# A change to a kernel

A Trainium2 kernel in Tile for eight cores. Each change is traced through the code before it is run; then its result is given, and at the end why.

## The inputs

From the reference program:

~~~python
D_MODEL = 1024
BATCH = 1
SEQ = 1024
DEPTH = 2
ROPE_THETA = 10000.0
QBLOCK = 128
NORM_EPS = 1e-6
NEG_INF = -1e30
MLA_HEADS = 8
MLA_Q_LORA = 384
MLA_KV_LORA = 256
MLA_NOPE = 64
MLA_ROPE = 32
MLA_V = 64
SWA_HEADS = 8
SWA_KV_HEADS = 2
SWA_HD = 64
SWA_WINDOW = 128
DIFF_HEADS = 4
DIFF_HD = 64
FOX_HEADS = 8
FOX_HD = 64
FORGET_BIAS_MEAN = 3.0
EVEN_WIDTH = MLA_HEADS * MLA_V + SWA_HEADS * SWA_HD
ODD_WIDTH = DIFF_HEADS * 2 * DIFF_HD + FOX_HEADS * FOX_HD
EVEN_SPLITS = [MLA_Q_LORA, MLA_KV_LORA, MLA_ROPE, SWA_HEADS * SWA_HD,
               SWA_KV_HEADS * SWA_HD, SWA_KV_HEADS * SWA_HD, EVEN_WIDTH]
ODD_SPLITS = [DIFF_HEADS * 2 * DIFF_HD, DIFF_HEADS * 2 * DIFF_HD, DIFF_HEADS * 2 * DIFF_HD,
              FOX_HEADS * FOX_HD, FOX_HEADS * FOX_HD, FOX_HEADS * FOX_HD, FOX_HEADS, ODD_WIDTH]
EVEN_IN = sum(EVEN_SPLITS)
ODD_IN = sum(ODD_SPLITS)
kernel_name = 'hybrid_mla_swa_diff_fox_block'
_drawn_inputs = setup_float32
def setup_float32(seed: int = 0) -> dict:
    key = jax.random.key(0)
    ks = jax.random.split(key, 20)
    n_even = (DEPTH + 1) // 2
    n_odd = DEPTH // 2
    def nrm(k, shape, std):
        return std * jax.random.normal(k, shape, jnp.float32)
    return {
        'x': nrm(ks[0], (BATCH, SEQ, D_MODEL), 1.0),
        'c': nrm(ks[1], (BATCH, D_MODEL), 1.0),
        'w_ada': nrm(ks[2], (DEPTH, D_MODEL, 3 * D_MODEL), 0.5 * D_MODEL ** -0.5),
        'b_ada': nrm(ks[3], (DEPTH, 3 * D_MODEL), 0.01),
        'g_pre': 1.0 + nrm(ks[4], (DEPTH, D_MODEL), 0.02),
        'g_post': 1.0 + nrm(ks[5], (DEPTH, D_MODEL), 0.02),
        'ev_w_in': nrm(ks[6], (n_even, D_MODEL, EVEN_IN), D_MODEL ** -0.5),
        'ev_q_norm': 1.0 + nrm(ks[7], (n_even, MLA_Q_LORA), 0.02),
        'ev_kv_norm': 1.0 + nrm(ks[8], (n_even, MLA_KV_LORA), 0.02),
        'ev_w_uq': nrm(ks[9], (n_even, MLA_Q_LORA, MLA_HEADS * (MLA_NOPE + MLA_ROPE)), MLA_Q_LORA ** -0.5),
        'ev_w_ukv': nrm(ks[10], (n_even, MLA_KV_LORA, MLA_HEADS * (MLA_NOPE + MLA_V)), MLA_KV_LORA ** -0.5),
        'ev_sinks': nrm(ks[11], (n_even, SWA_HEADS), 0.5),
        'ev_w_out': nrm(ks[12], (n_even, EVEN_WIDTH, D_MODEL), EVEN_WIDTH ** -0.5),
        'od_w_in': nrm(ks[13], (n_odd, D_MODEL, ODD_IN), D_MODEL ** -0.5),
        'od_forget_bias': FORGET_BIAS_MEAN + nrm(ks[14], (n_odd, FOX_HEADS), 0.5),
        'od_lambda': nrm(ks[15], (n_odd, 4, DIFF_HD), 0.1),
        'od_subln': 1.0 + nrm(ks[16], (n_odd, 2 * DIFF_HD), 0.02),
        'od_w_out': nrm(ks[17], (n_odd, ODD_WIDTH, D_MODEL), ODD_WIDTH ** -0.5),
    }
def setup_float32(seed=0):
    import zlib
    import numpy as np
    out = dict(_drawn_inputs(seed))
    spreads = {}
    factors = {'b_ada': 3.006,
     'g_pre': 5.278,
     'g_post': 6.526,
     'ev_q_norm': 8.0,
     'ev_kv_norm': 8.0,
     'ev_sinks': 8.0,
     'od_subln': 8.0}
    for name, (base, spread) in spreads.items():
        noise = np.random.default_rng([zlib.crc32(name.encode()), seed]).standard_normal(out[name].shape)
        drawn = base * np.exp(spread * noise) if base else spread * noise
        out[name] = __import__('jax').numpy.asarray(drawn.astype(out[name].dtype))
    for name, factor in factors.items():
        out[name] = (out[name] * factor).astype(out[name].dtype)
    return out
def setup_inputs():
    return {k: jnp.asarray(v).astype(jnp.bfloat16) for k, v in setup_float32(0).items()}
~~~

## The kernel

This version passes the check below. Parts that the changes do not touch are left out, as marked.

~~~python
import math
import numpy as np
import ml_dtypes
from concourse import mybir
import concourse.bass as bass
from concourse.replica_groups import get_cc_xor_peer_info
BF = mybir.dt.bfloat16
F16 = mybir.dt.float16
F32 = mybir.dt.float32
AX = mybir.AxisListType
ALU = mybir.AluOpType
ACTF = mybir.ActivationFunctionType
GROUPS = [list(range(8))]
SEQ = 1024
NEG = -1e30
EPS = 1e-6
LAM_INIT = 0.8 - 0.6 * math.exp(-0.3 * 1)
LOW, MID, TOP = [0, 1, 2, 3], [4, 5], [6, 7]
def input_shard_spec():
    ax = ("core_a", "core_b", "hbm")
    return {
        "w_ada": (None, None, ax),
        "b_ada": (None, ax),
    }
def _rope(dim):
    inv = 1.0 / (10000.0 ** (np.arange(0, dim, 2, dtype=np.float32) / dim))
    ang = np.arange(SEQ, dtype=np.float32)[:, None] * inv[None, :].astype(np.float32)
    c, s = np.cos(ang).astype(np.float32), np.sin(ang).astype(np.float32)
    return np.concatenate([c, c], 1), np.concatenate([-s, s], 1)
# ... lines 30 to 44 left out
HOP = 0.2
class Plan:
    class Slot:
        def __init__(self, kind):
            self.kind, self.users, self.held = kind, [], False
    class Task:
        pass
    def __init__(self, caps, idle=None):
        self.caps, self.idle, self.tasks, self.base = caps, idle, [], 0.0
    def slot(self, kind):
        return Plan.Slot(kind)
    def add(self, eng, dur, fn, deps=(), use=(), at=0.0, bias=0.0):
        t = Plan.Task()
        t.eng, t.dur, t.fn, t.at, t.bias = eng, dur, fn, at, bias
        t.base = self.base
        t.deps = [d for d in deps if d is not None]
        t.use, t.start, t.end, t.succ = list(use), None, None, []
        t.n = len(self.tasks)
        for h in t.use:
            h.users.append(t)
        for d in t.deps:
            d.succ.append(t)
        self.tasks.append(t)
        return t
    def send(self, us, fn, deps, bias=0.0):
        self.links = getattr(self, "links", 0) + 1
        return self.add("L%d" % self.links, us, None, [self.add("POOL", 0.25, fn, deps)], bias=bias)
# ... lines 72 to 117 left out
def kernel(tc, ins, outs):
    nc = tc.nc
    V, A, G, T, S = nc.vector, nc.scalar, nc.gpsimd, nc.tensor, nc.sync
# ... lines 121 to 128 left out
    with tc.sbuf_pool(name="per", bufs=1) as per, tc.sbuf_pool(name="wk", bufs=2) as wk, \
# ... lines 130 to 132 left out
        def P(shape, dt, name, tag=None):
            return per.tile(shape, dt, name=name, tag=tag or name)
        def W(shape, dt, tag, bufs=None):
            return wk.tile(shape, dt, tag=tag, name=tag, **({} if bufs is None else {"bufs": bufs}))
        def pS(shape, dt=F32):
            return psP.tile(shape, dt, tag="b", name="b")
        pT = pO = pF = pS
        mod0 = P([128, 8, 3], F32, "mod0")
        mod1 = P([128, 8, 3], F32, "mod1")
# ... lines 142 to 153 left out
        A.dma_start(out=id8[:], in_=id8_d[:])
# ... lines 155 to 157 left out
        G.dma_start(out=bv[:], in_=ins["b_ada"].rearrange("l (k p) -> (l k) p", p=128))
# ... lines 159 to 177 left out
        w0g = P([128, 8, 1024], BF, "w0g", "T3")
# ... lines 179 to 202 left out
        G.memset(sS[:, :, 320:322], 1.0)
        def rsqrt(ss, n, tag, mul=None):
            width = ss[0].shape[1]
            r = W([128, width], F32, tag)
            t = W([128, width], F32, tag + "t")
            if len(ss) == 2:
                V.scalar_tensor_tensor(t[:], ss[0], n * EPS, ss[1], op0=ALU.add, op1=ALU.add)
            else:
                V.tensor_scalar(t[:], ss[0], n * EPS, None, op0=ALU.add)
            G.tensor_tensor(r[:], t[:], mhalf[:, 0:width], op=ALU.pow)
            if mul:
                G.tensor_scalar(r[:], r[:], mul, None, op0=ALU.mult)
            return r
# ... lines 216 to 220 left out
        with cc_cm as cc:
            sems = list(cc.sems)
            def after(load, trigger):
                tc.add_manual_dep(load.ins, trigger.ins.name,
                                  mybir.DependencyInfo(mybir.DependencyClass.Sync, mybir.DependencyReason.DATA),
                                  reason="exchange before bulk load")
            wps = psW.tile([128, 512], F32, name="wps", tag="w")
            def warm_pe(n):
                for _ in range(n):
                    T.matmul(wps[:], wz[:, 0:128], wz[:], start=True, stop=True)
            mk = P([128, 8], F32, "mk")
            mks = list(range(8))
            def sent():
                c = mks.pop(0)
                G.memset(mk[:, c:c + 1], 0.0)
                return G.memset(mk[:, c:c + 1], 1.0)
            def a2a(dst, src, parts=None):
                sem = sems.pop(0)
                inc = 0
                for p, a, b in parts or [(128, 0, dst.shape[2])]:
                    inc += cc.remote_dma_broadcast_einops(dst[0:p, :, a:b], src[0:p, :, a:b], remote_sem=sem,
                                                          rearrange="R p S f -> S p R f")
                cc.wait_inc(sem, inc, acquire=[dst[:]])
            def allgather(dst, src):
                sem = sems.pop(0)
                inc = cc.remote_dma_broadcast_einops(dst[:], src[:], remote_sem=sem, repeat="R p f -> S p R f")
                cc.wait_inc(sem, inc, acquire=[dst[:]])
# ... lines 248 to 261 left out
            def ada_mm(wa, ps):
                for c in range(3):
                    for k in range(8):
                        T.matmul(ps[:, c, :], wa[:, k, c * 128:(c + 1) * 128], cond[:, k, :],
                                 start=(k == 0), stop=(k == 7))
            def ada_send(l, dst, ps):
                m = P([128, 3], F32, f"modme{l}")
                tmp = W([128, 3], F32, "adat")
                V.tensor_tensor(tmp[:], ps[:, :, 0], bcol[:, 3 * l:3 + 3 * l], op=ALU.add)
                last = V.tensor_tensor(m[:], ps[:, :, 1], tmp[:], op=ALU.add)
                allgather(dst, m)
                return last
            aps = pO([128, 3, 2])
            warm_pe(5)
            ada_mm(wada0, aps)
            jk = W([128, 1024], BF, "junk", bufs=1)
            ssx = W([128, 2], F32, "ssx")
            A.activation(jk[:, 0:512], xo[:, 0:512], ACTF.Square, accum_out=ssx[:, 0:1])
            V.scalar_tensor_tensor(jk[:, 512:1024], xo[:, 512:1024], 1.0, xo[:, 512:1024], op0=ALU.mult, op1=ALU.mult, accum_out=ssx[:, 1:2])
            r0 = rsqrt([ssx[:, 0:1], ssx[:, 1:2]], 1024, "r0")
            bps = pF([128, 6], BF)
            T.transpose(bps[:], bv[:], id8[0:6, 0:6])
            V.tensor_copy(bcol[:], bps[:])
            mod_ready = ada_send(0, mod0, aps)
            wada1 = P([128, 8, 384], BF, "wada1", "wada")
            after(S.dma_start(out=w0[:, :, 384:672], in_=w0d[:, :, 384:672]), sent())
# ... lines 288 to 297 left out
            sx = P([128, 1], F32, "sx")
            V.scalar_tensor_tensor(sx[:], ssx[:, 0:1], 1024 * EPS, ssx[:, 1:2], op0=ALU.add, op1=ALU.add)
            id32 = W([128, 128], F32, "gt", bufs=1)
            V.tensor_scalar(id32[:], ident[:], 32.0, None, op0=ALU.mult)
            gps = pO([128, 32], BF)
            T.transpose(gps[:], gv[:], identB[0:32, 0:32])
            V.tensor_copy(gcol[:], gps[:])
            warm_pe(8)
            dh = W([128, 128], F16, "dh", bufs=1)
            V.tensor_scalar(dh[:], id32[:], r0[:], None, op0=ALU.mult)
            dl = W([128, 128], F16, "dl", bufs=1)
            V.scalar_tensor_tensor(dl[:], id32[:], r0[:], dh[:], op0=ALU.mult, op1=ALU.subtract)
            xT = [pT([128, 4, 128]) for _ in range(2)]
            for k in range(8):
                T.matmul(xT[k // 4][:, k % 4, :], xo[:, k * 128:(k + 1) * 128], dh[:], start=True, stop=False)
                T.matmul(xT[k // 4][:, k % 4, :], xo[:, k * 128:(k + 1) * 128], dl[:], start=False, stop=True)
            nident = P([128, 128], F16, "nident")
            G.tensor_scalar(nident[:], ident[:], -1.0, None, op0=ALU.mult)
            def modulated(l, src, mod):
                modf = mod[:].rearrange("p r c -> p (r c)")
                a = P([128, 8], F32, f"a{l}")
                V.scalar_tensor_tensor(a[:], modf[:, 8:16], 1.0, gcol[:, 8 * l:8 + 8 * l], op0=ALU.add, op1=ALU.mult)
                h = P([128, 8, 128], F16, f"h{l}", "HT")
                for n in range(4):
                    V.tensor_scalar(h[:, n, :], src[0][:, n, :], a[:, n:n + 1], modf[:, n:n + 1], op0=ALU.mult, op1=ALU.add)
                    k = 4 + n
                    A.activation(h[:, k, :], src[1][:, n, :], ACTF.Identity, scale=a[:, k:k + 1], bias=modf[:, k:k + 1])
                return h, modf
            h0, modf0 = modulated(0, xT, mod0)
            KO = [0, 4, 1, 5, 2, 6, 3, 7]
            gpr, mods = {}, {0: modf0}
            def proj(ps, lhs, w, a, b, order=None):
                n = w.shape[1]
                order = order or list(range(n))
                for k in order:
                    T.matmul(ps, lhs[:, k, :], w[:, k, a:b], start=(k == order[0]), stop=(k == order[-1]))
            def rope(out, src, H, D, cos, sin, tag):
                h2 = D // 2
                t1 = W([128, H, D], F32, "r1" + tag, bufs=1)
                t2 = W([128, H, D], F32, "r2" + tag, bufs=1)
                V.tensor_tensor(t2[:, :, 0:h2], src[:, :, h2:D], sin[:, 0:h2].unsqueeze(1).broadcast_to([128, H, h2]), op=ALU.mult)
                V.tensor_tensor(t2[:, :, h2:D], src[:, :, 0:h2], sin[:, h2:D].unsqueeze(1).broadcast_to([128, H, h2]), op=ALU.mult)
                V.tensor_tensor(t1[:], src, cos.unsqueeze(1).broadcast_to([128, H, D]), op=ALU.mult)
                V.tensor_tensor(out, t1[:], t2[:], op=ALU.add)
            def rope16(out, src, H, cos, sin, tag):
                z = W([128, H, 64], F16, "rz" + tag, bufs=2)
                A.activation(z[:], src, ACTF.Identity)
                def rotate():
                    t1 = W([128, H, 64], F16, "r1" + tag, bufs=1)
                    t2 = W([128, H, 64], F16, "r2" + tag, bufs=1)
                    V.tensor_tensor(t2[:, :, 0:32], z[:, :, 32:64], sin[:, 0:32].unsqueeze(1).broadcast_to([128, H, 32]), op=ALU.mult)
                    V.tensor_tensor(t2[:, :, 32:64], z[:, :, 0:32], sin[:, 32:64].unsqueeze(1).broadcast_to([128, H, 32]), op=ALU.mult)
                    V.tensor_tensor(t1[:], z[:], cos.unsqueeze(1).broadcast_to([128, H, 64]), op=ALU.mult)
                    V.tensor_tensor(out, t1[:], t2[:], op=ALU.add)
                return rotate
            cK, sK, cQ, sQ = (trig16[:, i * 64:(i + 1) * 64] for i in range(4))
            c32, s32, cq32, sq32 = (trig[:, i * 32:32 + i * 32] for i in range(4))
            zc = pS([128, 384])
            proj(zc[:], h0, w0, 0, 384, KO)
            zk = pS([128, 288])
            proj(zk[:], h0, w0, 384, 672, KO)
            warm_pe(4)
            ssl = W([128, 2], F32, "ssl")
            jkl = W([128, 1024], BF, "junk", bufs=1)
            A.activation(jkl[:, 0:384], zc[:], ACTF.Square, accum_out=ssl[:, 0:1])
            rq = rsqrt([ssl[:, 0:1]], 384, "rq", 384 ** 0.5)
            A.activation(jkl[:, 0:256], zk[:, 0:256], ACTF.Square, accum_out=ssl[:, 1:2])
            lat = W([128, 640], F16, "lat", bufs=1)
            V.scalar_tensor_tensor(lat[:, 0:384], zc[:], rq[:], latn[:, 0:384], op0=ALU.mult, op1=ALU.mult)
            rkv = rsqrt([ssl[:, 1:2]], 256, "rkv", 16.0)
            krr = W([128, 1, 32], F16, "krr")
            rope(krr[:], zk[:, 256:288].rearrange("p (h d) -> p h d", h=1), 1, 32, c32, s32, "k32")
# ... lines 370 to 397 left out
            def kT_mm(g):
                for h in range(4):
                    for k in range(2):
                        T.matmul(kTp[g][:, h, :], wkv4[:, k, 4 * g + h, 0:64], latT[:, 3 + k, :], start=(k == 0), stop=(k == 1))
# ... lines 402 to 427 left out
            def tiled(pieces):
                tiles = []
                for p in sorted(pieces, key=lambda p: -len(p[2])):
                    for t in tiles:
                        if sum(len(q[2]) for q in t) + len(p[2]) <= 4:
                            t.append(p)
                            break
                    else:
                        tiles.append([p])
                return tiles
            class Att:
                def __init__(self, r, arow, naug, qaug, voff, dv, window, emit):
                    self.r, self.arow, self.naug = r, arow, naug
                    self.qaug, self.voff, self.dv, self.window, self.emit = qaug, voff, dv, window, emit
                    self.se, self.p = {}, {}
                def keys(self, i):
                    return list(range(max(i - 1, 0) if self.window else 0, i + 1))
# ... lines 445 to 455 left out
                        def mm():
                            bx["t"] = t = pS([128, 512])
                            o = 0
                            for i, c, js in tile:
                                w = len(js) * 128
                                T.matmul(t[:, o:o + w], self.r[:, i, 0:128], self.r[:, js[0]:js[-1] + 1, 128:256], start=True, stop=True)
                                o += w
                        def rd():
                            o = 0
                            for i, c, js in tile:
                                w = len(js) * 128
                                src = bx["t"][:, o:o + w]
                                if js[-1] == i:
                                    m1 = 896 if self.window and len(js) == 2 else 640
                                    V.tensor_tensor_reduce(src, src, cb[:, m1 - w:m1], 1.0, NEG,
                                                           op0=ALU.add, op1=ALU.max, accum_out=red[:, i - i0:i - i0 + 1])
                                else:
                                    V.tensor_reduce(red[:, 4 + i - i0:5 + i - i0], src, axis=AX.X, op=ALU.max)
                                o += w
# ... lines 475 to 479 left out
                    def comb():
                        dst = self.qaug[:, i0:i0 + m, 0]
                        if self.window:
                            V.tensor_tensor(dst, red[:, 0:m], sinkf[:].broadcast_to([128, m]), op=ALU.max)
                        elif i0 >= 4:
                            V.tensor_tensor(dst, red[:, 0:m], red[:, 4:4 + m], op=ALU.max)
                        else:
                            V.tensor_copy(dst, red[:, 0:m])
                    return pl.add("DVE", 0.13, comb, done)
                def row(self, pl, blocks, dep):
                    a, b, i0, m = self.arow, self.arow + self.naug, blocks[0], len(blocks)
                    h, bx = pl.slot("ps"), {}
                    def mm():
                        bx["t"] = t = pS([128, 512])
                        for n, i in enumerate(blocks):
                            T.matmul(t[a:b, n * 128:(n + 1) * 128], self.qaug[:, i, :], nident[:], start=True, stop=True)
                    def ev():
                        A.activation(self.r[a:b, i0:i0 + m, 0:128], bx["t"][a:b, 0:m * 128].rearrange("p (m q) -> p m q", m=m), ACTF.Identity)
                    def se():
                        self.se[i0] = W([128, 4], F32, "se", bufs=2)
                        A.activation(self.se[i0][:, 0:m], self.qaug[:, i0:i0 + m, 0], ACTF.Exp, scale=-1.0, bias=sinkf[:])
# ... lines 501 to 510 left out
                        def mm():
                            bx["t"] = t = pS([128, 4, 128])
                            for n, (i, j) in enumerate(part):
                                mask = (n, i != j) in masked
                                T.matmul(t[:, n, :], self.r[:, j, 128:256], self.r[:, i, 0:128], start=True, stop=not mask)
                                if mask:
                                    m1 = 1024 if j == i else 896
                                    T.matmul(t[:, n, :], identB, cb[:, m1:m1 + 128], start=False, stop=True)
                        def ex():
                            bx["p"] = p = W([128, 4, 128], BF, "pe", bufs=7)
                            A.activation(p[:, 0:len(part), :], bx["t"][:, 0:len(part), :], ACTF.Exp)
                            for n, key in enumerate(part):
                                self.p[key] = p[:, n, :]
# ... lines 524 to 534 left out
                    def mm():
                        bx["op"] = op = pS([128, m, dv + 1])
                        for n, i in enumerate(blocks):
                            js = self.keys(i)
                            for j in js:
                                T.matmul(op[:, n, :], self.p[i, j], self.r[:, j, self.voff:self.voff + dv + 1],
                                         start=(j == js[0]), stop=(j == js[-1]))
                    def ev():
                        op = bx["op"]
                        den = op[:, :, dv]
                        if self.window:
                            d = W([128, 4], F32, "den", bufs=4)
                            V.tensor_tensor(d[:, 0:m], den, self.se[i0][:, 0:m], op=ALU.add)
                            den = d[:, 0:m]
                        rec = W([128, 4], F32, "rec", bufs=8)
                        V.reciprocal(rec[:, 0:m], den)
                        V.tensor_tensor(self.emit[:, i0:i0 + m, :], op[:, :, 0:dv],
                                        rec[:, 0:m].unsqueeze(2).broadcast_to([128, m, dv]), op=ALU.mult)
                    t = pl.add("PE", len(ks) * (0.034 if dv < 100 else 0.066), mm, [d[2] for d in mine], [h] + [d[1] for d in mine])
                    return pl.add("DVE", 0.28 + (0.22 if self.window else 0.0) + 0.00105 * m * dv, ev, [t, self.sdep if self.window else None], [h])
                def build(self, pl, groups, deps, step, base=0.0):
                    outs_ = []
                    for n, g in enumerate(groups):
                        pl.base = base + 2.0 * (len(groups) - 1 - n)
                        ex = self.st(pl, g, self.row(pl, g, self.scores(pl, g, deps)))
                        for b in range(0, len(g), step):
                            outs_.append(self.pv(pl, g[b:b + step], ex))
                    pl.base = 0.0
                    return outs_
            def group_T(pl, blocks, emits, deps):
                h, bx = pl.slot("ps"), {}
                def mm():
                    bx["t"] = t = pS([128, len(blocks), 128], F16)
                    for n, src in enumerate(blocks):
                        T.transpose(t[:, n, :], src, ident[:])
                t = pl.add("PE", 0.066 * len(blocks), mm, deps, [h])
                return [pl.add(e, d, lambda f=f: f(bx["t"]), [t], [h]) for e, d, f in emits]
            def project(pl, lhs, w, a, b, deps, at=0.0, parts=4, order=None, shape=None, bias=0.0):
                h, bx = pl.slot("ps"), {}
                ks = order or list(range(w.shape[1]))
                per_ = len(ks) // parts
                def mm(p):
                    if p == 0:
                        bx["z"] = pS(shape or [128, b - a])
                    for k in ks[p * per_:(p + 1) * per_]:
                        T.matmul(bx["z"][:], lhs[:, k, :], w[:, k, a:b], start=(k == ks[0]), stop=(k == ks[-1]))
# ... lines 581 to 583 left out
                return t, h, bx
            def gate(pl, sg, lhs, w, c, deps, at):
                t, h, bx = project(pl, lhs, w, c, c + 512, deps, at)
                hg = pl.slot("gt")
                def th():
                    bx["t"] = W([128, 512], F32, "gt", bufs=1)
                    A.activation(bx["t"][:], bx["z"][:], ACTF.Tanh, scale=0.5)
                t = pl.add("ACT", 0.5, th, [t], [h, hg])
                return pl.add("DVE", 0.62, lambda: V.scalar_tensor_tensor(sg[:, c:c + 512], bx["t"][:], 1.0, bx["z"][:], op0=ALU.add, op1=ALU.mult), [t], [h, hg])
            def gate_row(pl, l, deps):
                gp = P([128, 1024], F16, f"gp{l}", "GP")
                gpr[l] = gp
                bx = {}
                def cols():
                    gc = W([128, 8], F32, "gc")
                    G.tensor_tensor(gc[:], mods[l][:, 16:24], gcol[:, 16 + 8 * l:24 + 8 * l], op=ALU.mult)
                    bx["gb"] = gb = W([128, 8, 128], F16, "gb", bufs=1)
                    G.tensor_scalar(gb[:], gc[:].unsqueeze(2).broadcast_to([128, 8, 128]), 32.0, None, op0=ALU.mult)
                t0 = pl.add("POOL", 2.9, cols, deps)
                out = []
                for b in range(2):
                    h = pl.slot("ps")
                    def mm(b=b):
                        bx[b] = ps = pS([128, 512])
                        for k in range(4):
                            T.matmul(ps[:, k * 128:(k + 1) * 128], bx["gb"][:, 4 * b + k, :], ident[:], start=True, stop=True)
                    t = pl.add("PE", 0.27, mm, [t0], [h])
                    out.append(pl.add("ACT", 0.48, lambda b=b: A.activation(gp[:, b * 512:(b + 1) * 512], bx[b][:], ACTF.Identity), [t], [h]))
                return out
# ... lines 613 to 622 left out
                        def mm(y=y, n=n):
                            if y not in bx:
                                bx[y] = pS([128, 512])
                            for q in range(2):
                                k = c0 + 2 * n + q
                                T.matmul(bx[y][:], ogT[:, k, :], wo[:, k, y * 512:(y + 1) * 512],
                                         start=(first and n == 0 and q == 0), stop=(not first and n == 1 and q == 1))
# ... lines 630 to 634 left out
            osS = P([128, 8, 64], F16, "osS")
            sg0 = P([128, 1024], F16, "sg0", "SG")
            og0 = P([128, 1024], F16, "og0", "OG")
            ogT0 = P([128, 8, 128], F16, "ogT0", "OGT")
            box = {}
            pl = Plan({"ps": 7, "pe": 7, "gt": 1, "s": 4, "t": 3}, warm_pe)
            half = sS[0:64].rearrange("p (b e) f -> p b e f", e=2)
            pl.base = 6.0
            def rope_task(t, h, bx, out, H, c_, s_, tag, src):
                ev = {}
                def a_():
                    ev["rot"] = rope16(out, src(), H, c_, s_, tag)
                t = pl.add("ACT", 0.5 if H == 8 else 0.16, a_, [t], [h])
                return pl.add("DVE", 1.2 if H == 8 else 0.6, lambda: ev["rot"](), [t])
            t, hq, bq = project(pl, h0, w0, 672, 1184, [], parts=1)
            tq_ = rope_task(t, hq, bq, zrq[:], 8, cQ, sQ, "s64", lambda: bq["z"][:].rearrange("p (h d) -> p h d", h=8))
            t, hk, bk = project(pl, h0, w0, 1184, 1440, [], parts=1)
            tk_ = rope_task(t, hk, bk, zrk[:], 2, cK, sK, "k64", lambda: bk["z"][:, 0:128].rearrange("p (h d) -> p h d", h=2))
            done = [pl.add("ACT", 0.48, lambda: box.__setitem__("s_ready", A.activation(
                sS[:, :, 256:320].rearrange("p (g a) d -> p g a d", g=2),
                bk["z"][:, 128:256].rearrange("p (g d) -> p g d", g=2).unsqueeze(2).broadcast_to([128, 2, 4, 64]), ACTF.Identity)), [t], [hk])]
            for g in range(2):
                def q_ev(e, eng, g=g):
                    def run(tp):
                        dst, src = half[:, 2 * g:2 * g + 2, e, 0:128], tp[64 * e:64 * e + 64]
                        box["s_ready"] = A.activation(dst, src, ACTF.Identity)
                    return run
                eng = "ACT"
# ... lines 663 to 667 left out
            def sent_swa():
                a2a(rS, sS, [(64, 0, 256), (128, 256, 322)])
                after(S.dma_start(out=w0g[:, :, 512:1024], in_=w0d[:, :, 1952:2464]), sent())
                S.dma_start(out=wada1[:], in_=ins["w_ada"][1].rearrange("(k p) n -> p k n", p=128))
                S.dma_start(out=wo0[:, 0:4, :], in_=wo0d[:, 0:4, :])
                S.dma_start(out=wo0[:, 4:8, :], in_=wo0d[:, 4:8, :])
            def clear(r_, a, b):
                G.memset(r_[64:128, a:b, 0:256], 0.0)
                if r_ is not rF:
                    G.memset(r_[64:65, a:b, 128:256], 1.0)
                else:
                    G.memset(rF[64:67, a:b, 0:128], -1.0)
                    G.memset(rF[64:65, a:b, 0:128], 0.0)
            t_clear = [pl.add("POOL", 1.5, lambda q=q: clear(rS, q, q + 4), bias=12.0) for q in (0, 4)]
            s_in = pl.send(2.75, sent_swa, done, bias=8.0)
            pl.base = 0.0
            m_in = pl.add("LINK", 3.9, None)
            for r_ in (rD, rF):
                for q in (0, 4):
                    pl.add("POOL", 1.5, lambda r_=r_, q=q: clear(r_, q, q + 4), [s_in])
            mla = Att(rM, 96, 1, qaM, 256, 64, False, osM)
            swa = Att(rS, 64, 1, qaS, 256, 64, True, osS)
            om = mla.build(pl, [LOW, TOP, MID], [m_in], 4, 2.0)
            osw = swa.build(pl, [LOW, MID + TOP], [s_in], 4)
            def sent_m():
                a2a(oM, osM)
                after(S.dma_start(out=w1qk[:, :, 0:512], in_=w1d[:, :, 0:512]), sent())
            def sent_s():
                a2a(oS, osS)
                after(S.dma_start(out=w1qk[:, :, 512:1024], in_=w1d[:, :, 512:1024]), sent())
                for c in range(0, 1024, 512):
                    S.dma_start(out=w1f[:, :, c:c + 512], in_=w1d[:, :, 1536 + c:2048 + c])
                S.dma_start(out=wff[:], in_=w1d[:, :, 3072:3080])
            m_out = pl.send(2.6, sent_m, om)
            sg_ev = []
            for c in (0, 512):
                pl.base = 5.0 if c == 0 else 1.0
                sg_ev.append(gate(pl, sg0, h0, w0g, c, [], 7.5 + c / 110))
            pl.base = 0.0
            s_out = pl.send(2.6, sent_s, osw)
            gate_row(pl, 0, [s_in])
            ha, ba = pl.slot("ps"), {}
            def ada1_mm():
                ba["ps"] = pS([128, 3, 2])
                ada_mm(wada1, ba["ps"])
            t = pl.add("PE", 0.6, ada1_mm, [], [ha], at=17.0, bias=9.0)
            m1, mtmp = P([128, 3], F32, "modme1"), P([128, 3], F32, "adat1")
            def ada1_ev():
                V.tensor_tensor(mtmp[:], ba["ps"][:, :, 0], bcol[:, 3:6], op=ALU.add)
                V.tensor_tensor(m1[:], ba["ps"][:, :, 1], mtmp[:], op=ALU.add)
            t = pl.add("DVE", 0.27, ada1_ev, [t], [ha])
            pl.add("POOL", 1.4, lambda: allgather(mod1, m1), [t])
            def og_task(og, o, sg, c, deps):
                def run():
                    V.scalar_tensor_tensor(og[:, c:c + 256], o[:].rearrange("p h d -> p (h d)")[:, c % 512:c % 512 + 256], 0.5, sg[:, c:c + 256], op0=ALU.mult, op1=ALU.mult)
                return pl.add("DVE", 0.33, run, deps)
            ys = [pl.slot("ps"), pl.slot("ps")], {}
            pl.base = 4.0
            ogs = [og_task(og0, oM, sg0, c, [m_out, sg_ev[0]]) for c in (0, 256)]
            t = out_half(pl, og0, ogT0, wo0, 0, ogs, ys, True, 18.0)
            pl.base = 0.0
            ogs = [og_task(og0, oS, sg0, c, [s_out, sg_ev[1]]) for c in (512, 768)]
            out_half(pl, og0, ogT0, wo0, 4, ogs, ys, False, 21.2, t)
            pl.run()
            w1v = P([128, 8, 1024], BF, "w1v", "T3")
            for c in range(0, 1024, 512):
                S.dma_start(out=w1v[:, :, c:c + 512], in_=w1d[:, :, 1024 + 1536 * (c // 512):1536 + 1536 * (c // 512)])
            y0 = [ys[1][0], ys[1][1]]
            def post_norm(y, gp, mid=None):
                ss = W([128, 2], F32, "sy")
                jk = W([128, 1024], BF, "junk", bufs=1)
                yg = W([128, 1024], F32, "yg", bufs=1)
                a, b = slice(0, 512), slice(512, 1024)
                A.activation(jk[:, a], y[0][:], ACTF.Square, accum_out=ss[:, 0:1])
                V.tensor_tensor(yg[:, a], y[0][:], gp[:, a], op=ALU.mult)
                A.activation(jk[:, b], y[1][:], ACTF.Square, accum_out=ss[:, 1:2])
                if mid:
                    mid(yg)
                r = rsqrt([ss[:, 0:1], ss[:, 1:2]], 1024, "ry")
                V.tensor_tensor(yg[:, b], y[1][:], gp[:, b], op=ALU.mult)
                return yg, r
            A.activation(warm[:], warm[:], ACTF.Ln)
            warm_pe(20)
            sb = W([128, 4], F32, "ss1")
            xh = P([128, 1024], F16, "xh", "OG")
            def cross(yg, b):
                sl = slice(b * 512, (b + 1) * 512)
                V.scalar_tensor_tensor(xh[:, sl], yg[:, sl], 2.0, xo[:, sl], op0=ALU.mult, op1=ALU.mult, accum_out=sb[:, 2 + b:3 + b])
            yg, r = post_norm(y0, gpr[0], lambda yg: cross(yg, 0))
            sD = P([128, 8, 386], F16, "sD", "SA")
            sF = P([128, 8, 324], F16, "sF", "SB")
            G.memset(sD[:, :, 384:386], 1.0)
            G.memset(sF[:, :, 320:324], 1.0)
            w1g = P([128, 8, 1024], BF, "w1g", "T4")
            S.dma_start(out=w1g[:, :, 0:512], in_=w1d[:, :, 3080:3592])
            wo1 = P([128, 8, 1024], BF, "wo1", "T1")
            wo1d = ins["od_w_out"][0].rearrange("(k p) n -> p k n", p=128)
            x1 = P([128, 1024], F32, "x1")
            jk1 = W([128, 1024], BF, "junk", bufs=1)
            cross(yg, 1)
            for b in range(2):
                sl = slice(b * 512, (b + 1) * 512)
                A.activation(jk1[:, sl], yg[:, sl], ACTF.Square, accum_out=sb[:, b:b + 1])
            u_, v_, s1_ = (W([128, 1], F32, "s1" + str(n)) for n in range(3))
            V.scalar_tensor_tensor(u_[:], sb[:, 0:1], sb[:, 1:2], r[:], op0=ALU.add, op1=ALU.mult)
            V.scalar_tensor_tensor(v_[:], sb[:, 2:3], u_[:], sb[:, 3:4], op0=ALU.add, op1=ALU.add)
            V.scalar_tensor_tensor(s1_[:], v_[:], r[:], sx[:], op0=ALU.mult, op1=ALU.add)
            r1 = W([128, 1], F32, "r1n")
            G.tensor_tensor(r1[:], s1_[:], mhalf[:, 0:1], op=ALU.pow)
            r32 = W([128, 1], F32, "r32")
            G.tensor_scalar(r32[:], r1[:], 32.0, None, op0=ALU.mult)
            V.scalar_tensor_tensor(x1[:, 0:512], yg[:, 0:512], r[:], xo[:, 0:512], op0=ALU.mult, op1=ALU.add)
            V.scalar_tensor_tensor(x1[:, 512:1024], yg[:, 512:1024], r[:], xo[:, 512:1024], op0=ALU.mult, op1=ALU.add)
            mods[1] = mod1[:].rearrange("p r c -> p (r c)")
            kaug = P([128, 8, 3], F16, "kaug")
            G.memset(kaug[:], 1.0)
            ones16 = P([128, 128], F16, "ones16")
            G.memset(ones16[:], 1.0)
            econst = P([128, 8], F32, "econst")
            G.memset(econst[:], math.e)
            qaF = P([128, 8, 3], F16, "qaF")
            G.memset(qaF[:], 1.0)
            sublc = P([128, 128], F32, "sublc")
            G.tensor_scalar(sublc[:], subln[:], 0.5 * (1.0 - LAM_INIT) * 128 ** 0.5, None, op0=ALU.mult)
            xhT = [pT([128, 4, 128], F16) for _ in range(2)]
            for b in range(2):
                sl = slice(b * 512, (b + 1) * 512)
                if b == 1:
                    V.tensor_scalar(xh[:, sl], x1[:, sl], r1[:], 32.0, op0=ALU.mult, op1=ALU.mult)
                else:
                    A.activation(xh[:, sl], x1[:, sl], ACTF.Copy, scale=r32[:])
                for k in range(4 * b, 4 * b + 4):
                    T.transpose(xhT[b][:, k % 4, :], xh[:, k * 128:(k + 1) * 128], ident[:])
            h1, modf1 = modulated(1, xhT, mod1)
            pl = Plan({"ps": 7, "pe": 7, "gt": 1, "s": 4, "t": 3}, warm_pe)
            sD2 = sD[0:64].rearrange("p (b e) f -> p b e f", e=2)
            sv4 = sD[:].rearrange("p (h e) f -> p h e f", e=2)
            sF2 = sF[0:64].rearrange("p (b e) f -> p b e f", e=2)
            d_done = []
            def keep(name, x):
                box[name] = x
            for n, (c_, s_) in enumerate(((cQ, sQ), (cK, sK))):
                t, h, bx = project(pl, h1, w1qk, n * 512, (n + 1) * 512, [], order=KO, parts=1)
                zr = W([128, 8, 64], F16, "zr", bufs=2)
                t = rope_task(t, h, bx, zr[:], 8, c_, s_, "s64", lambda bx=bx: bx["z"][:].rearrange("p (h d) -> p h d", h=8))
                for g in range(2):
                    def ev(e, eng, g=g, n=n):
                        def run(tp):
                            dst, src = sD2[:, 2 * g:2 * g + 2, e, n * 128:(n + 1) * 128], tp[64 * e:64 * e + 64]
                            keep("d_ready", A.activation(dst, src, ACTF.Identity)) if eng == "ACT" else V.tensor_copy(dst, src)
                        return run
                    eng = "ACT" if g == 0 else "DVE"
                    d_done += group_T(pl, [zr[:, 4 * g + 2 * b:4 * g + 2 * b + 2, :].rearrange("p h d -> p (h d)") for b in range(2)],
                                      [(eng, 0.27 if g == 0 else 0.2, ev(e, eng)) for e in range(2)], [t])
            t, h, bd = project(pl, h1, w1v, 0, 512, [], parts=1)
            t = pl.add("ACT", 0.48, lambda: A.activation(sv4[:, :, 0, 256:384], bd["z"][:].rearrange("p (h d) -> p h d", h=4), ACTF.Identity), [t], [h])
            d_done.append(pl.add("POOL", 0.55, lambda: G.tensor_copy(sv4[:, :, 1, 256:384], sv4[:, :, 0, 256:384]), [t]))
            def sent_d():
                a2a(rD, sD, [(64, 0, 256), (128, 256, 386)])
                after(S.dma_start(out=w1g[:, :, 512:1024], in_=w1d[:, :, 3592:4104]), sent())
            d_in = pl.send(3.4, sent_d, d_done, bias=10.0)
            f_done = []
            for n in range(2):
                h, bx = pl.slot("ps"), {}
                t = None
                for b in range(4):
                    def mm(b=b, n=n, bx=bx):
                        if b == 0:
                            bx["z"] = pS([128, 4, 128])
                        c0 = n * 512 + b * 128
                        for k in range(8):
                            T.matmul(bx["z"][:, b, :], w1f[:, k, c0:c0 + 128], h1[:, k, :], start=(k == 0), stop=(k == 7))
                    t = pl.add("PE", 0.53, mm, [t], [h])
                for e in range(2):
                    def ev(e=e, n=n, bx=bx):
                        return A.activation(sF2[:, :, e, n * 128:(n + 1) * 128], bx["z"][64 * e:64 * e + 64], ACTF.Copy, scale=0.125 if n == 0 else 1.0)
                    f_done.append(pl.add("ACT", 0.48, lambda ev=ev: keep("f_ready", ev()), [t], [h]))
            t, hf, bf_ = project(pl, h1, wff, 0, 8, [], parts=1, bias=3.0)
            fx, fab, fe, fl, fmn, lf = (P([128, 8], F32, "f" + str(n)) for n in range(6))
            def f_abs():
                V.tensor_tensor(fx[:], bf_["z"][:], fbias[:], op=ALU.add)
                V.scalar_tensor_tensor(fab[:], fx[:], -1.0, fx[:], op0=ALU.mult, op1=ALU.min)
                V.tensor_scalar(fmn[:], fx[:], 0.0, None, op0=ALU.min)
            def f_ln():
                A.activation(fl[:], fe[:], ACTF.Ln, bias=1.0)
                A.activation(warm[:], warm[:], ACTF.Tanh)
            def f_split():
                V.tensor_tensor(lf[:], fmn[:], fl[:], op=ALU.subtract)
                V.tensor_copy(sF[:, :, 322], lf[:])
                V.tensor_tensor(sF[:, :, 323], lf[:], sF[:, :, 322], op=ALU.subtract)
            t = pl.add("DVE", 0.35, f_abs, [t], [hf])
            t = pl.add("POOL", 1.8, lambda: G.tensor_tensor(fe[:], econst[:], fab[:], op=ALU.pow), [t])
            t_ln = t = pl.add("ACT", 1.5, f_ln, [t])
            f_done.append(pl.add("DVE", 0.48, f_split, [t]))
            t, h, bv_ = project(pl, h1, w1v, 512, 1024, [])
            f_done.append(pl.add("ACT", 0.48, lambda: keep("f_ready", A.activation(
                sF[:, :, 256:320], bv_["z"][:].rearrange("p (h d) -> p h d", h=8), ACTF.Identity)), [t], [h]))
            def sent_f():
                a2a(rF, sF, [(64, 0, 256), (128, 256, 324)])
                m = sent()
                for k in range(0, 8, 4):
                    after(S.dma_start(out=wo1[:, k:k + 4, :], in_=wo1d[:, k:k + 4, :]), m)
            f_in = pl.send(3.1, sent_f, f_done + [pl.tasks[d_in.n - 1]])
            hs, bs = pl.slot("ps"), {}
            def fs_mm():
                bs["f"] = fps = pS([128, 8])
                for n in range(2):
                    T.matmul(fps[:], upper[:], rF[:, :, 322 + n], start=(n == 0), stop=False)
                for i in range(7):
                    for n in range(2):
                        T.matmul(fps[:, i + 1:8], ones16[:], rF[:, i, 322 + n:323 + n].broadcast_to([128, 7 - i]), start=False, stop=(i == 6 and n == 1))
            def fs_ev():
                V.tensor_copy(kaug[:, :, 1], bs["f"][:])
                V.tensor_tensor(kaug[:, :, 2], bs["f"][:], kaug[:, :, 1], op=ALU.subtract)
            t = pl.add("PE", 0.4, fs_mm, [f_in], [hs])
            t = pl.add("DVE", 0.28, fs_ev, [t], [hs])
            k_in = []
            for b in range(2):
                h = pl.slot("ps")
                def fr_mm(b=b):
                    bs[b] = kap = pS([128, 4, 128])
                    for j in range(4):
                        T.matmul(kap[64:67, j, :], kaug[:, 4 * b + j, :], ident[:], start=True, stop=True)
                t2 = pl.add("PE", 0.27, fr_mm, [t], [h])
                k_in.append(pl.add("ACT", 0.48, lambda b=b: A.activation(rF[64:67, 4 * b:4 * b + 4, 128:256], bs[b][64:67], ACTF.Identity), [t2], [h]))
            osD = P([128, 8, 128], F16, "osD")
            osF = P([128, 8, 64], F16, "osF")
# ... lines 895 to 901 left out
            fox = Att(rF, 64, 3, qaF, 256, 64, False, osF)
            odn = dif.build(pl, [LOW, TOP, MID], [d_in, t_ln], 2, 4.0)
            ofx = fox.build(pl, [LOW, TOP, MID], [f_in] + k_in, 4)
            d_out = pl.send(2.9, lambda: a2a(oD, osD), odn, bias=2.0)
            sg_ev = [gate(pl, sg1, h1, w1g, c, [d_in], a_) for c, a_ in ((0, 9.0), (512, 14.5))]
            gate_row(pl, 1, [])
            def lam_a():
                bs["lt"] = lt = W([128, 2, 64], F32, "lt", bufs=1)
                lp4 = lamp[:].rearrange("p (a b d) -> p a b d", a=2, b=2)
                V.tensor_tensor(lt[:], lp4[:, :, 0, :], lp4[:, :, 1, :], op=ALU.mult)
                bs["ls"] = ls = W([128, 2], F32, "ls")
                V.tensor_reduce(ls[:], lt[:], axis=AX.X, op=ALU.add)
            def lam_b():
                bs["le"] = le = W([128, 2], F32, "le")
                A.activation(le[:], bs["ls"][:], ACTF.Exp)
# ... lines 917 to 919 left out
            t_sgd = pl.add("POOL", 1.2, lambda: G.tensor_tensor(
                sgd[:], sg1[:, 0:512].rearrange("p (h d) -> p h d", h=4), sublc[:].unsqueeze(1).broadcast_to([128, 4, 128]), op=ALU.mult), [sg_ev[0]])
            def d_combine():
                o4 = oD[:].rearrange("p (h e) f -> p h e f", e=2)
                bs["od"] = od = W([128, 4, 128], F32, "od", bufs=1)
                V.scalar_tensor_tensor(od[:], o4[:, :, 1, :], nlam[:], o4[:, :, 0, :], op0=ALU.mult, op1=ALU.add)
            def d_square():
                bs["sq"] = sqd = W([128, 4, 128], F32, "yg", bufs=1)
                G.tensor_tensor(sqd[:], bs["od"][:], bs["od"][:], op=ALU.mult)
            def d_sum():
                bs["sd"] = ssd = W([128, 4], F32, "ssd")
                V.tensor_reduce(ssd[:], bs["sq"][:], axis=AX.X, op=ALU.add)
                bs["rdt"] = t = W([128, 4], F32, "rdt")
                V.tensor_scalar(t[:], ssd[:], 128 * EPS, None, op0=ALU.add)
            def d_pow():
                bs["rd"] = r = W([128, 4], F32, "rd")
                G.tensor_tensor(r[:], bs["rdt"][:], mhalf[:, 0:4], op=ALU.pow)
            def d_scale(hs_):
                for h in hs_:
                    V.scalar_tensor_tensor(og1[:, h * 128:(h + 1) * 128], bs["od"][:, h, :], bs["rd"][:, h:h + 1], sgd[:, h, :], op0=ALU.mult, op1=ALU.mult)
# ... lines 940 to 956 left out
            for arm in tc.SwitchCoreId([mybir.EngineType.Pool], n=128):
                rank = arm.logical % 8
                for sl, sem in zip(cols, recv):
# ... lines 960 to 963 left out
                    else:
                        total = sum(bin(get_cc_xor_peer_info(arm.logical + r_, r_).peer_dma_mask).count("1") for r_ in range(1, 8))
                        cc.wait_inc(sem, total, acquire=[xall[:, 1:8, sl]])
            od_ = outs[0][0].rearrange("(r p) d -> p r d", p=128)
            for a, b, n in ((0, 512, 1), (512, 1024, 3)):
# ... lines 969 to 972 left out
~~~

## The check

Each version is built for the chip and then run in the instruction-level simulator with its race detector on. The run must end, and the outputs must be finite and agree with the reference within bounds. A version can fail by a data race, a semaphore race, a deadlock, NaN or inf, wrong values, a read of memory that it has not written, or a refusal by the build. The simulator fills memory that was never written with NaN and refuses most reads of bytes that still belong to an earlier tile. Tile gives a tile its slot at its first write; tiles of one tag take their slots in the order in which the code first writes them, while other ready work may be reordered; a deadlock over slots is found when the kernel is built.

## Change 1, to the kernel above

~~~diff
--- before.py
+++ after.py
@@ -313,17 +313,22 @@
                 T.matmul(xT[k // 4][:, k % 4, :], xo[:, k * 128:(k + 1) * 128], dl[:], start=False, stop=True)
             nident = P([128, 128], F16, "nident")
             G.tensor_scalar(nident[:], ident[:], -1.0, None, op0=ALU.mult)
-            def modulated(l, src, mod):
+            g32 = P([128, 8], F32, "g32")
+            G.tensor_scalar(g32[:], gcol[:, 8:16], 32.0, None, op0=ALU.mult)
+            def scale_col(l, mod):
                 modf = mod[:].rearrange("p r c -> p (r c)")
                 a = P([128, 8], F32, f"a{l}")
-                V.scalar_tensor_tensor(a[:], modf[:, 8:16], 1.0, gcol[:, 8 * l:8 + 8 * l], op0=ALU.add, op1=ALU.mult)
+                V.scalar_tensor_tensor(a[:], modf[:, 8:16], 1.0, gcol[:, 8 * l:8 + 8 * l] if l == 0 else g32[:], op0=ALU.add, op1=ALU.mult)
+                return a
+            def modulated(l, src, mod, a):
+                modf = mod[:].rearrange("p r c -> p (r c)")
                 h = P([128, 8, 128], F16, f"h{l}", "HT")
                 for n in range(4):
                     V.tensor_scalar(h[:, n, :], src[0][:, n, :], a[:, n:n + 1], modf[:, n:n + 1], op0=ALU.mult, op1=ALU.add)
                     k = 4 + n
                     A.activation(h[:, k, :], src[1][:, n, :], ACTF.Identity, scale=a[:, k:k + 1], bias=modf[:, k:k + 1])
                 return h, modf
-            h0, modf0 = modulated(0, xT, mod0)
+            h0, modf0 = modulated(0, xT, mod0, scale_col(0, mod0))
             KO = [0, 4, 1, 5, 2, 6, 3, 7]
             gpr, mods = {}, {0: modf0}
             def proj(ps, lhs, w, a, b, order=None):
@@ -681,7 +686,7 @@
             t_clear = [pl.add("POOL", 1.5, lambda q=q: clear(rS, q, q + 4), bias=12.0) for q in (0, 4)]
             s_in = pl.send(2.75, sent_swa, done, bias=8.0)
             pl.base = 0.0
-            m_in = pl.add("LINK", 3.9, None)
+            m_in = pl.add("LINK", 3.2, None)
             for r_ in (rD, rF):
                 for q in (0, 4):
                     pl.add("POOL", 1.5, lambda r_=r_, q=q: clear(r_, q, q + 4), [s_in])
@@ -702,7 +707,7 @@
             sg_ev = []
             for c in (0, 512):
                 pl.base = 5.0 if c == 0 else 1.0
-                sg_ev.append(gate(pl, sg0, h0, w0g, c, [], 7.5 + c / 110))
+                sg_ev.append(gate(pl, sg0, h0, w0g, c, [], 6.5 + c / 100))
             pl.base = 0.0
             s_out = pl.send(2.6, sent_s, osw)
             gate_row(pl, 0, [s_in])
@@ -740,14 +745,17 @@
                 a, b = slice(0, 512), slice(512, 1024)
                 A.activation(jk[:, a], y[0][:], ACTF.Square, accum_out=ss[:, 0:1])
                 V.tensor_tensor(yg[:, a], y[0][:], gp[:, a], op=ALU.mult)
+                se = W([128, 1], F32, "sye")
+                G.tensor_scalar(se[:], ss[:, 0:1], 1024 * EPS, None, op0=ALU.add)
                 A.activation(jk[:, b], y[1][:], ACTF.Square, accum_out=ss[:, 1:2])
                 if mid:
                     mid(yg)
-                r = rsqrt([ss[:, 0:1], ss[:, 1:2]], 1024, "ry")
+                r = W([128, 1], F32, "ry")
+                G.tensor_scalar(r[:], ss[:, 1:2], se[:], -0.5, op0=ALU.add, op1=ALU.pow)
                 V.tensor_tensor(yg[:, b], y[1][:], gp[:, b], op=ALU.mult)
                 return yg, r
             A.activation(warm[:], warm[:], ACTF.Ln)
-            warm_pe(20)
+            warm_pe(18)
             sb = W([128, 4], F32, "ss1")
             xh = P([128, 1024], F16, "xh", "OG")
             def cross(yg, b):
@@ -774,8 +782,7 @@
             V.scalar_tensor_tensor(s1_[:], v_[:], r[:], sx[:], op0=ALU.mult, op1=ALU.add)
             r1 = W([128, 1], F32, "r1n")
             G.tensor_tensor(r1[:], s1_[:], mhalf[:, 0:1], op=ALU.pow)
-            r32 = W([128, 1], F32, "r32")
-            G.tensor_scalar(r32[:], r1[:], 32.0, None, op0=ALU.mult)
+            a1 = scale_col(1, mod1)
             V.scalar_tensor_tensor(x1[:, 0:512], yg[:, 0:512], r[:], xo[:, 0:512], op0=ALU.mult, op1=ALU.add)
             V.scalar_tensor_tensor(x1[:, 512:1024], yg[:, 512:1024], r[:], xo[:, 512:1024], op0=ALU.mult, op1=ALU.add)
             mods[1] = mod1[:].rearrange("p r c -> p (r c)")
@@ -793,12 +800,12 @@
             for b in range(2):
                 sl = slice(b * 512, (b + 1) * 512)
                 if b == 1:
-                    V.tensor_scalar(xh[:, sl], x1[:, sl], r1[:], 32.0, op0=ALU.mult, op1=ALU.mult)
+                    V.tensor_scalar(xh[:, sl], x1[:, sl], r1[:], None, op0=ALU.mult)
                 else:
-                    A.activation(xh[:, sl], x1[:, sl], ACTF.Copy, scale=r32[:])
+                    A.activation(xh[:, sl], x1[:, sl], ACTF.Copy, scale=r1[:])
                 for k in range(4 * b, 4 * b + 4):
                     T.transpose(xhT[b][:, k % 4, :], xh[:, k * 128:(k + 1) * 128], ident[:])
-            h1, modf1 = modulated(1, xhT, mod1)
+            h1, modf1 = modulated(1, xhT, mod1, a1)
             pl = Plan({"ps": 7, "pe": 7, "gt": 1, "s": 4, "t": 3}, warm_pe)
             sD2 = sD[0:64].rearrange("p (b e) f -> p b e f", e=2)
             sv4 = sD[:].rearrange("p (h e) f -> p h e f", e=2)
@@ -825,7 +832,7 @@
             def sent_d():
                 a2a(rD, sD, [(64, 0, 256), (128, 256, 386)])
                 after(S.dma_start(out=w1g[:, :, 512:1024], in_=w1d[:, :, 3592:4104]), sent())
-            d_in = pl.send(3.4, sent_d, d_done, bias=10.0)
+            d_in = pl.send(3.55, sent_d, d_done, bias=10.0)
             f_done = []
             for n in range(2):
                 h, bx = pl.slot("ps"), {}
@@ -867,7 +874,7 @@
                 m = sent()
                 for k in range(0, 8, 4):
                     after(S.dma_start(out=wo1[:, k:k + 4, :], in_=wo1d[:, k:k + 4, :]), m)
-            f_in = pl.send(3.1, sent_f, f_done + [pl.tasks[d_in.n - 1]])
+            f_in = pl.send(3.4, sent_f, f_done + [pl.tasks[d_in.n - 1]])
             hs, bs = pl.slot("ps"), {}
             def fs_mm():
                 bs["f"] = fps = pS([128, 8])
~~~

### Trace

1. The hunks, in the diff's order.
 - Hunk 1: new tile `g32` [128, 8] F32 in `per`, written by Pool from `gcol[:, 8:16]`. `modulated` is split: `scale_col(l, mod)` builds `a{l}`, and `modulated` takes `a`. For l = 1 the gain operand becomes `g32[:]`.
 - Hunk 2: the `m_in` LINK estimate goes from 3.9 to 3.2.
 - Hunk 3: the gate `at` values go from 7.5 + c/110 to 6.5 + c/100.
 - Hunk 4: `post_norm` drops `rsqrt`. A Pool instruction writes `se` (new tag "sye"), and a second Pool instruction writes `r` (tag "ry") by add then pow. `warm_pe(20)` becomes 18.
 - Hunk 5: `r32` goes away and `a1 = scale_col(1, mod1)` is issued before `x1`.
 - Hunk 6: `xh` is scaled by `r1` alone, and `modulated(1, ...)` takes `a1`.
 - Hunks 7 and 8: send estimates, 3.4 to 3.55 and 3.1 to 3.4.

2. Algebra of the moved 32. Before, `xh` = x1·r1·32 with r1 = (sum + 1024·EPS)^-0.5, and `a1` = (1 + scale)·gcol[8:16]. After, `xh` = x1·r1 and `a1` = (1 + scale)·32·gcol[8:16]. The old slice for l = 1 was `gcol[:, 8 * l:8 + 8 * l]` = 8:16, the slice that `g32` copies. The product `xhT`·a is the same, and the shift `modf[:, n:n+1]` is added after the product, so it must not be scaled, and it is not. For l = 0 the slice 0:8 and the 32 inside `id32` both stay, so no factor is applied twice.

3. Does the smaller `xh` lose F16 precision? A unit-rms row gives values near 1/32 = 0.031. The smallest normal F16 is about 6e-5, so typical values keep the full mantissa. An element below that loses at most about 3e-8, which after the factor 32 is 1e-6 against a row of order 1. This closes.

4. Is the other half of `xh` treated alike? For b = 0, `A.activation(xh[:, sl], x1[:, sl], ACTF.Copy, scale=r1[:])`; for b = 1, `V.tensor_scalar(xh[:, sl], x1[:, sl], r1[:], None, op0=ALU.mult)`. Both multiply by r1 only. `r1` is [128, 1] F32 and is written by the Pool pow on `s1_` above. The earlier `xh` content from `cross` is a discard output whose sums go to `sb`; Tile orders that overwrite.

5. Who writes `gcol` before `g32` reads it? `V.tensor_copy(gcol[:], gps[:])` comes earlier in program order, so Tile records the dependency. Is `gcol` reachable by Pool? `gate_row` has `G.tensor_tensor(gc[:], mods[l][:, 16:24], gcol[:, ...])`, so it is not in PSUM. `g32` is SBUF and keeps its own tag; no later tile in the printed lines takes that tag.

6. Does `scale_col(1, mod1)` read `mod1` too early? `allgather(mod1, m1)` is issued from a POOL task of the first plan, and `pl.run()` precedes the new call. `cc.wait_inc(sem, inc, acquire=[dst[:]])` covers the whole tile, so the read of `modf[:, 8:16]` has its producer. Could the wait, now earlier on VectorE, close a cycle? The send needs `m1`, written by `ada1_ev` in the first plan. Nothing after `a1` on VectorE feeds any core's send of `mod1`, so no cycle forms. `a1` lives in `per` under its own tag and holds until `modulated`.

7. The new Pool chain in `post_norm`. `G.tensor_scalar(se[:], ss[:, 0:1], 1024 * EPS, None, op0=ALU.add)` reads the first accumulator output. Then `G.tensor_scalar(r[:], ss[:, 1:2], se[:], -0.5, op0=ALU.add, op1=ALU.pow)` gives (ss1 + ss0 + 1024·EPS)^-0.5, the same value that the old sum and `mhalf` pow gave. The base is positive, so no NaN arises.

8. Legality of that instruction. All its operands are [128, 1] F32 in SBUF, with one pointer scalar and one immediate, the shape that `V.tensor_scalar(..., r1[:], 32.0, ...)` used on VectorE. Pow on Pool appears as `op=ALU.pow` in `tensor_tensor`. The Trainium skill does not say whether pow is accepted as op1 of a Pool tensor_scalar; no printed line shows that form, so a small doubt remains.

9. Is there a hazard between `se` and `r` on Pool? The page "GPSIMD Engine Reference" says that consecutive Pool instructions are not a barrier when one reads partitions that another core wrote. Here `r` on partition p reads `se` on the same partition, so each core reads only its own 16. Tile tracks the read after write as well. ScalarE writes `ss[:, 1:2]` while Pool reads `ss[:, 0:1]`: these are different bytes.

10. Slots of the small tags. `post_norm` writes one "sye" and one "ry" per call, with bufs = 2. The first `r` is read last by the two `x1` instructions, and a second call, if the left-out tail has one, takes the other slot. Tags "ryt" and "r32" disappear and "sye" and "g32" appear: growth is about nil.

11. Does the earlier gate read `w0g` before it is loaded? `w0g[:, :, 512:1024]` is loaded inside `sent_swa`, and gate c = 512 has deps `[]`. Its `at` moves from 7.5 + 4.65 = 12.15 to 6.5 + 5.12 = 11.62. What must precede is `sent_swa`, whose inputs are: projections of eight matmuls each, ACT 0.5, the q rotation 1.2, k rotation 0.6, a few transposes and ACT copies of 0.3 to 0.5. That sums to about 5 to 7, with base 6.0, and the send itself has bias 8.0. The two `t_clear` tasks take 3.0 of POOL, from time 0.
 The LINK end at 3.2 lets MLA LOW work, base 2.0 + 4.0 = 6.0, compete 0.7 sooner on DVE; its score tiles are a few tenths each. A delay past 11.6 is not indicated, and the move costs 0.5 of a margin of several. How `run` breaks ties is left out. The first gate reads columns 0:512, whose load is among the left-out lines before the plan.

12. `ada1_mm` keeps `at=17.0` and reads `wada1`, loaded in the same `sent_swa`; it is unaffected.

13. Can the changed estimates reorder exchanges into a fault? Every core builds the same order, `sems.pop(0)` runs at emission, and each exchange keeps its own semaphore. `f_in` keeps the dependency `pl.tasks[d_in.n - 1]`, so d precedes f. `sent()` is called the same number of times, so `mks` does not run short. The pool limits "ps" 7, "pe" 7, "gt" 1 are modelled by slots in the plan. "se" has bufs 2 and swa has two groups; each "rec" and "den" is used within its own task. No new hold over a slot appears.

14. `warm_pe(18)` drops two discarded matmuls into `wps`, which nothing in the printed lines reads.

15. Weighing: values agree by algebra, each new read has an earlier writer, and no slot or semaphore count changes. The riskiest new access is the read of `mod1` in `scale_col(1, mod1)`, closed by `cc.wait_inc(sem, inc, acquire=[dst[:]])` in `allgather`. Residual risks are the Pool add-then-pow form and the unseen plan order. The forecast is a pass.

Verdict before the run: it passes the check (chance of passing: 90 in 100).

### Result

The version was refused by the build.

~~~text
AssertionError: tensor_scalar on nc.gpsimd: op0=add and op1=pow must each be one of bypass, add, subtract, mult, max, min, is_equal, is_gt, is_ge, is_le, is_lt, the Pool engine's TENSOR_SCALAR op set (neuron-cc: NCC_IXCG966 "Instruction engine check failed (Pool)"; a bit-vector op pair is a Vector-engine-only form there, NCC_IBIR766). not_equal and the bit-vector ops run on nc.vector.tensor_scalar; divide, pow, mod and abs_max on neither engine's tensor_scalar
~~~

## Trying a fix

Steps 8 and 15 of the trace left this form open as a doubt. The message settles it: `G.tensor_scalar(r[:], ss[:, 1:2], se[:], -0.5, op0=ALU.add, op1=ALU.pow)` in `post_norm` has op1=pow, which lies outside the Pool TENSOR_SCALAR op set, and VectorE's tensor_scalar does not take pow either. A repair has to supply the power through Pool's `tensor_tensor` with `mhalf`, as `rsqrt` does.

~~~diff
--- before.py
+++ after.py
@@ -751,6 +751,8 @@
                 if mid:
                     mid(yg)
+                st = W([128, 1], F32, "ryt")
+                G.tensor_tensor(st[:], ss[:, 1:2], se[:], op=ALU.add)
                 r = W([128, 1], F32, "ry")
-                G.tensor_scalar(r[:], ss[:, 1:2], se[:], -0.5, op0=ALU.add, op1=ALU.pow)
+                G.tensor_tensor(r[:], st[:], mhalf[:, 0:1], op=ALU.pow)
                 V.tensor_tensor(yg[:, b], y[1][:], gp[:, b], op=ALU.mult)
                 return yg, r
~~~

Pool `tensor_tensor` with pow on [128, 1] F32 operands already stands in `rsqrt` and at `r1`, and the add gives the same positive base, so the refusal should go. The sum stays on Pool, within each core's own partitions. The tag "ryt" returns with the shape it had before, and only "sye" and `g32` add a few bytes. What remains is a fault that the refusal hid, most likely in the unseen plan order or in SBUF space. Chance of passing: 88 in 100.

The patched version passed the check.

The run confirms that the refusal is gone and that no second fault showed; the patched version was not run on a chip. The patch cures the fault: no Pool `tensor_scalar` carries pow any more, and the sum stays on Pool with the early `se`. It gives up the fusion of add and pow into one instruction. The try said that a repair "has to" take this way, which is more than the message says: it bars pow from `tensor_scalar` on Pool and VectorE and names no single replacement. The printed code shows no other `tensor_scalar` with pow, so no other place needs mending.

## Why change 1 failed

The rule comes from the message: each of `op0` and `op1` must be in the op set of the instruction on its engine. The assertion is on the op pair itself, so values, order and slots play no part. Before the change, `rsqrt` kept these lines legal: it did the sum with `V.scalar_tensor_tensor` and the power with `G.tensor_tensor`, a different instruction whose pow the build accepts.

On a chip. The build refuses this version, so no program exists and nothing reaches a chip.

The trace in hindsight. Step 8 went wrong. It reached the right line and asked the right question, then recorded that "a small doubt remains" and moved on, treating pow in `tensor_tensor` as partial support for pow in `tensor_scalar`. The printed code gave a hint: the visible Pool pows, in `rsqrt`, `r1`, `fe` and `d_pow`, are all `tensor_tensor`, and `rsqrt` reads a constant tile `mhalf` where an immediate -0.5 would have been simpler. That detour does not prove the rule, but it should have outweighed the assumption. Step 8 also supported the operand shape by a VectorE `tensor_scalar`, which says nothing of Pool's ops.

Step 15 then named `mod1` as the riskiest access, though step 6 had closed it, and listed the pow form only as a residual. The patched version passed with the early read of `mod1` and the plan estimates unchanged, so the other residual, the unseen plan order, brought no failure.

To carry over. When a change puts a new op into a Pool or VectorE `tensor_scalar`, or moves one there from another instruction or engine, check each of `op0` and `op1` against that instruction's op set on that engine. Pow, divide, mod and abs_max are in neither engine's set; pow accepted in a Pool `tensor_tensor` does not carry over.
